# A change to a kernel

A Trainium2 kernel in raw Bass. Each change is traced through the code before it is run; then its result is given, and at the end why.

## The inputs

From the reference program:

~~~python
D_MODEL = 1024
BATCH = 1
SEQ = 256
DEPTH = 2
MEM_LEN = 256
EPS = 1e-6
SB_HEADS = 8
SB_HEAD_DIM = 64
SB_WIDTH = SB_HEADS * SB_HEAD_DIM
SB_BLOCK = 128
GLA_HEADS = 4
GLA_DK = 64
GLA_DV = 128
GLA_KW = GLA_HEADS * GLA_DK
GLA_VW = GLA_HEADS * GLA_DV
GLA_GATE_RANK = 16
GLA_GATE_TAU = 16.0
GLA_CHUNK = 64
CA_HEADS = 4
CA_HEAD_DIM = 128
CA_WIDTH = CA_HEADS * CA_HEAD_DIM
N_BRANCH = 3
IN_SPLITS = (SB_WIDTH, SB_WIDTH, SB_WIDTH, GLA_KW, GLA_KW, GLA_VW, GLA_GATE_RANK, GLA_VW, CA_WIDTH, N_BRANCH * D_MODEL)
IN_WIDTH = 3 * SB_WIDTH + 2 * GLA_KW + 2 * GLA_VW + GLA_GATE_RANK + CA_WIDTH + N_BRANCH * D_MODEL
D_FF = 2816
N_EXPERTS = 8
TOP_K = 2
D_FF_EXPERT = 3584
N_DENSE = (DEPTH + 1) // 2
N_MOE = DEPTH // 2
kernel_name = 'hybrid_sb_gla_memxattn_moe_trunk'
_drawn_inputs = setup_inputs
def setup_inputs(seed: int = 0) -> dict:
    key = jax.random.key(seed)
    ks = jax.random.split(key, 24)
    f32 = jnp.float32
    L = DEPTH
    def nrm(k, shape, fan_in):
        return jax.random.normal(k, shape, f32) * (fan_in ** -0.5)
    def gain(k, shape):
        return 1.0 + 0.1 * jax.random.normal(k, shape, f32)
    return {
        'x': jax.random.normal(ks[0], (BATCH, SEQ, D_MODEL), f32),
        'mem': jax.random.normal(ks[1], (BATCH, MEM_LEN, D_MODEL), f32),
        'mix_norm_g': gain(ks[2], (L, D_MODEL)),
        'w_in': nrm(ks[3], (L, D_MODEL, IN_WIDTH), D_MODEL),
        'sb_q_g': gain(ks[4], (L, SB_HEAD_DIM)),
        'sb_k_g': gain(ks[5], (L, SB_HEAD_DIM)),
        'gla_a_up': nrm(ks[6], (L, GLA_GATE_RANK, GLA_KW), GLA_GATE_RANK),
        'gla_a_b': 0.1 * jax.random.normal(ks[7], (L, GLA_KW), f32),
        'gla_o_g': gain(ks[8], (L, GLA_DV)),
        'ca_q_g': gain(ks[9], (L, CA_HEAD_DIM)),
        'ca_k_g': gain(ks[10], (L, CA_HEAD_DIM)),
        'mem_norm_g': gain(ks[11], (L, D_MODEL)),
        'w_mem_kv': nrm(ks[12], (L, D_MODEL, 2 * CA_WIDTH), D_MODEL),
        'w_br_sb': nrm(ks[13], (L, SB_WIDTH, D_MODEL), SB_WIDTH),
        'w_br_gla': nrm(ks[14], (L, GLA_VW, D_MODEL), GLA_VW),
        'w_br_ca': nrm(ks[15], (L, CA_WIDTH, D_MODEL), CA_WIDTH),
        'w_out': nrm(ks[16], (L, D_MODEL, D_MODEL), D_MODEL),
        'ffn_norm_g': gain(ks[17], (L, D_MODEL)),
        'ff_w_gate_up': nrm(ks[18], (N_DENSE, D_MODEL, 2 * D_FF), D_MODEL),
        'ff_w_down': nrm(ks[19], (N_DENSE, D_FF, D_MODEL), D_FF),
        'moe_w_router': nrm(ks[20], (N_MOE, D_MODEL, N_EXPERTS), D_MODEL),
        'moe_w_gate_up': nrm(ks[21], (N_MOE, N_EXPERTS, D_MODEL, 2 * D_FF_EXPERT), D_MODEL),
        'moe_w_down': nrm(ks[22], (N_MOE, N_EXPERTS, D_FF_EXPERT, D_MODEL), D_FF_EXPERT),
    }
def setup_inputs(seed=0):
    import zlib
    import numpy as np
    out = dict(_drawn_inputs(seed))
    spreads = {}
    factors = {'ca_q_g': 2.844}
    for name, (base, spread) in spreads.items():
        noise = np.random.default_rng([zlib.crc32(name.encode()), seed]).standard_normal(out[name].shape)
        drawn = base * np.exp(spread * noise) if base else spread * noise
        out[name] = __import__('jax').numpy.asarray(drawn.astype(out[name].dtype))
    for name, factor in factors.items():
        out[name] = (out[name] * factor).astype(out[name].dtype)
    return out
~~~

## The kernel

This version passes the check below. Parts that the changes do not touch are left out, as marked.

~~~python
from contextlib import ExitStack
import concourse.bass as bass
from concourse import mybir
F32 = mybir.dt.float32
F32R = mybir.dt.float32r
I32 = mybir.dt.int32
U32 = mybir.dt.uint32
ALU = mybir.AluOpType
ACT = mybir.ActivationFunctionType
AX = mybir.AxisListType
P = 128
SEQ, DM, MEM = 256, 1024, 256
NT = SEQ // P
# ... lines 14 to 16 left out
BW = 512
SB_HEADS, SB_DH = 8, 64
GLA_HEADS, GLA_DK, GLA_DV, GLA_CHUNK, GATE_RANK, GATE_TAU = 4, 64, 128, 64, 16, 16.0
CA_HEADS, CA_DH = 4, 128
# ... lines 21 to 33 left out
EXP_RAW, LOAD = 21, 3
# ... lines 35 to 38 left out
FF_BLOCKS = [(c, min(BW, D_FF - c)) for c in range(0, D_FF, BW)]
FF_PARTS = [FF_BLOCKS[:3], FF_BLOCKS[3:]]
FF_KT = 3 * BW // P
STEP = [(c, min(DM, D_EXP - c)) for c in range(0, D_EXP, DM)]
STEPS = len(STEP)
GU = [KT * 2 * w // EXP_SLAB for _, w in STEP]
DN = [w // P * DM // EXP_SLAB for _, w in STEP]
EXP_SLABS = sum(GU) + sum(DN)
SINGLE_SLOTS = 2
SINGLE = SINGLE_SLOTS * EXP_SLABS
# ... lines 49 to 54 stand in the diff
TURN = (EXP_RAW - SINGLE) % FIRST_RAW
def blocks_of(i):
    return BLOCKS_AT[i] if type(i) is int and i < len(BLOCKS_AT) else FEW_BLOCKS
def column(n):
    return slice(n, n + 1) if type(n) is int else bass.ds(n, 1)
def is_first(i):
    return type(i) is int and i == 0
WIDE_BLOCKS, FEW_BLOCKS = 3, 2
CAP, FEW = WIDE_BLOCKS * LANE, FEW_BLOCKS * LANE
BLOCKS_AT = (3, 2, 3, 2, 3, 3, 2)
FEW_SLOTS = EXPERTS - BLOCKS_AT.count(WIDE_BLOCKS)
RANK_OF_SLOT = (0, 1, 5, 2, 6, 7, 3, 4)
OVER = 6
# ... lines 68 to 86 left out
def product_table(w_in, w_mem_kv, w_br, w_out, ff_gu, ff_down):
    table = []
    def add(name, layer, kind, lhs, slabs, width, banks, taker):
        p = Product(name, layer, kind, lhs, slabs, width, banks, taker)
        p.first = sum(len(q.slabs) for q in table)
        p.end = p.first + len(slabs)
        p.before = [q for q in table if q.banks & banks][-3:]
# ... lines 94 to 98 left out
    def cols(name, layer, w, c, width, lhs, taker, pair=None):
# ... lines 100 to 108 left out
        add(name, layer, "cols", lhs, slabs, width, pairs[pair], taker)
    def rows(name, layer, w, r, n, lhs, banks):
        slabs = [w[r + P * k:r + P * (k + 1), :] for k in range(n)]
        add(name, layer, "rows", lhs, slabs, DM, banks, "rows")
    for l in range(LAYERS):
        cols("mem_k", l, w_mem_kv[l], 0, BW, "xt0", "act")
        for name, c in (("sb_q", C_SBQ), ("sb_k", C_SBK), ("sb_v", C_SBV)):
            cols(name, l, w_in[l], c, BW, "xt1", "act")
        cols("mem_v", l, w_mem_kv[l], BW, BW, "xt0", "act")
# ... lines 118 to 125 left out
        if l == 0:
            for part in FF_PARTS:
                for c, width in part:
                    cols("ff_gate", l, ff_gu, c, width, "xt0", "act", 0)
                    cols("ff_up", l, ff_gu, D_FF + c, width, "xt0", "dve", 1)
                rows("ff_down", l, ff_down, part[0][0], sum(x[1] for x in part) // P, "ht", four)
    [p for p in table if p.name == "ff_gate"][0].set_groups([GROUP], {0})
    return table
def trunk(nc, x_in, mem_in, mix_norm_g, w_in, sb_q_g, sb_k_g, gla_a_up, gla_a_b, gla_o_g, ca_q_g,
# ... lines 135 to 143 left out
    with ExitStack() as ctx:
        def sb(name, shape, dt=F32):
            return ctx.enter_context(nc.sbuf_tensor(name, shape, dt))
        def sem(name):
            return ctx.enter_context(nc.semaphore(name))
        xs = sb("xs", [P, NT, DM])
        head_gains = sb("head_gains", [P, LAYERS, 5])
        ms = sb("ms", [P, 8])
        rstd = sb("rstd", [P, 8])
        hms, hrs = sb("hms", [P, 16]), sb("hrs", [P, 16])
        half = sb("half", [P, 16])
        nms, nrstd = sb("nms", [P, NT]), sb("nrstd", [P, NT])
        mem_rstd = sb("mem_rstd", [P, NT])
        ident = sb("ident", [P, P])
        neg_tri = sb("neg_tri", [P, P])
        neg_one = sb("neg_one", [P, P])
        rev_tri = sb("rev_tri", [P, P])
        slot_i = sb("slot_i", [1, 1 + EXPERTS + OVER], I32)
        topu = sb("topu", [P, NT, EXPERTS], U32)
        route_w = sb("route_w", [P, KT, EXPERTS])
        route_g = sb("route_g", [P, KT])
        hn = sb("hn", [P, NT, DM])
        with ExitStack() as trunk_only:
            def early(name, shape, dt=F32):
                return trunk_only.enter_context(nc.sbuf_tensor(name, shape, dt))
            qT = early("qT", [P, 4, SEQ])
            kT = early("kT", [P, 4, SEQ])
# ... lines 171 to 176 left out
            cqT = early("cqT", [P, CA_HEADS, SEQ])
# ... lines 178 to 186 left out
            xt0 = early("xt0", [P, 2, KT, SEQ], F32R)
            tri = early("tri", [P, 2, P], F32R)
            a_up = early("a_up", [BIAS + 1, LAYERS, GLA_HEADS * GLA_DK])
            gaT = early("gaT", [BIAS + 1, SEQ])
            cum_tri = early("cum_tri", [P, P])
        exp_raw = sb("exp_raw", [P, EXP_RAW, EXP_SLAB])
        yf = sb("yf", [P, 2, WIDE_BLOCKS * OUT], F32R)
        hs = sb("hs", [P, WIDE_BLOCKS * STEP[0][1] // LANES])
# ... lines 195 to 201 stand in the diff
        route_s = hf[:, 1, 512:768].rearrange("p (t c) -> p t c", t=NT)
        route_pick = small[:, 0:EXPERTS]
        exp_slots = [exp_raw[:, n, :] for n in range(EXP_RAW)] + [exp_extra[:, :]]
        route_x = exp_raw[:, 19, :].rearrange("p (t k c) -> p t k c", t=NT, k=KT)
# ... lines 206 to 208 left out
        ht = r1[:, 0:2 * FF_KT * SEQ].rearrange("p (s k t) -> p s k t", s=2, k=FF_KT)
# ... lines 210 to 222 left out
        ecT, einvT = view(1024, 2, SEQ), view(1536, 2, SEQ)
        erev, kend = view(2048, NT, 256), view(2560, NT, 256)
        qdT, kiT = view(3072, 2, SEQ), view(3584, 2, SEQ)
# ... lines 226 to 229 left out
        pT = view(2048, NT, CA_HEADS, SEQ)
        utri, ones = neg_tri, neg_one
        iota_c = rev_tri
        def sm(a, *dims):
# ... lines 234 to 236 left out
            v = small[:, a:a + n]
# ... lines 238 to 240 left out
        picks = small[:, 32:64].rearrange("p (c t e) -> p c t e", c=2, t=NT)
# ... lines 242 to 246 left out
        count, key, rank, cap, few = (sm(240 + 8 * i, E) for i in range(5))
        base = sm(288, OVER)
        pos, comb = sm(296, NT, E), sm(312, NT, E)
        ahead_of = sm(328, E, E)
# ... lines 251 to 257 stand in the diff
        raw_ready = [sem(f"raw_ready{i}") for i in range(RAW)]
        hi_ready, lo_ready, slab_used = sem("hi_ready"), sem("lo_ready"), sem("slab_used")
        taken = {"act": sem("act_took"), "dve": sem("dve_took"), "rows": sem("tile_took")}
        tile_done, left_done = sem("tile_done"), sem("left_done")
        side_ready, side_free = sem("side_ready"), sem("side_free")
# ... lines 263 to 307 left out
        def place(i, j):
            n = i * EXP_SLABS + j if type(i) is int else SINGLE
            return PLACES[(n + TURN) % FIRST_RAW if n < SINGLE else j % EXP_RAW]
# ... lines 311 to 321 left out
        def token_column(i, b):
            if is_first(i):
                return (b + 1) * BW
            return DM + (BW if type(i) is int and i == 1 else 0) + b * OUT
        def banks_before(i):
            known = min(i, len(BLOCKS_AT)) if type(i) is int else len(BLOCKS_AT)
# ... lines 328 to 341 stand in the diff
            return w_raw[:, j % RAW, :]
        def by_rows(a):
            return a.rearrange("p (k c) -> p k c", k=KT)
        def stacked(s):
# ... lines 346 to 351 left out
        def in_order(side_work, product, alone):
# ... lines 353 to 364 left out
            for p in table:
# ... lines 366 to 371 left out
                elif p.name in ("branch0", "branch1", "branch2"):
                    finish({"branch0": "sb", "branch1": "gla", "branch2": "ca"}[p.name])
# ... lines 374 to 384 left out
        def side_names(p):
            return {"mem_k": ["head"], "sb_q": ["head"], "sb_k": ["head"], "ca_q": ["head"],
                    "sb_v": ["sb"], "gla_r": ["gla", "ca"], "ff_up": ["ff"]}.get(p.name, [])
        NORMED = ("mem_k", "sb_q", "sb_k", "ca_q")
        def split_slabs(p, splits_until, side, take, edge):
            for g, group in enumerate(p.groups):
                s = p.first + group[0] + 1 + AHEAD
                splits_until(s)
                if g not in p.by_tile:
                    side()
                    continue
                if g == 0:
                    edge("first")
# ... lines 398 to 443 left out
        def hidden_tile(p):
            c = [q for q in table if q.name == "ff_up"].index(p)
            part = [x for x in FF_PARTS if FF_BLOCKS[c] in x][0]
            return (FF_BLOCKS[c][0] - part[0][0]) // P
        @block.sync
        def _(sp):
# ... lines 450 to 504 left out
            def expert_slabs(e, i):
                end = EXP_SLABS if type(i) is int else END
                for j in range(0, end, LOAD):
                    sp.wait_ge(slab_used, i * EXP_SLABS + (PRE + j + LOAD - EXP_RAW))
                    n, at = j % EXP_RAW, place(i, j)
# ... lines 510 to 518 left out
            first = first_slabs()
            for s, src in enumerate(flat):
                if s == 2:
                    sp.dma_start(xs[:, :, :], tokens).then_inc(x_loaded, 16)
# ... lines 523 to 550 left out
            for t in range(NT):
                sp.wait_ge(added, slots * NT + (t + 1))
                sp.dma_start(result[:, t, :], xs[:, t, :]).then_inc(stored, 16)
            sp.wait_ge(stored, NT * 16)
        @block.gpsimd
        def _(pool):
            steps = 0
            def link(ins):
                nonlocal steps
                steps += 1
                ins.then_inc(pool_step, 1)
                pool.wait_ge(pool_step, steps)
# ... lines 563 to 652 left out
            def sb_work(l):
                for c in range(SB_HEADS // 2):
                    k = 4 * l + c
                    pool.wait_ge(sb_uu, k + 1)
                    link(pool.affine_select(out=sb_u[:, :, 0:P], in_=sb_u[:, :, 0:P],
                                            compare_op=ALU.is_gt, fill=0.0, base=0,
                                            pattern=[[0, 2], [1, P]], channel_multiplier=-1))
                    pool.affine_select(out=sb_u[:, :, SEQ:SEQ + P], in_=sb_u[:, :, SEQ:SEQ + P],
                                       compare_op=ALU.is_gt, fill=0.0, base=0,
                                       pattern=[[0, 2], [1, P]], channel_multiplier=-1)\
# ... lines 663 to 668 left out
                    link(pool.affine_select(out=sb_w[:, :, 0:P], in_=sb_w[:, :, 0:P],
                                            compare_op=ALU.is_gt, fill=0.0, base=0,
                                            pattern=[[0, 2], [1, P]], channel_multiplier=-1))
                    pool.affine_select(out=sb_w[:, :, SEQ:SEQ + P], in_=sb_w[:, :, SEQ:SEQ + P],
                                       compare_op=ALU.is_gt, fill=0.0, base=0,
                                       pattern=[[0, 2], [1, P]], channel_multiplier=-1)\
# ... lines 675 to 679 left out
            def gla_work(l):
# ... lines 681 to 689 left out
                pool.affine_select(out=scT, in_=scT, compare_op=ALU.is_ge, fill=0.0, base=0,
                                   pattern=[[0, 8], [1, P]], channel_multiplier=-1)\
# ... lines 692 to 706 left out
            def side_work(p):
                l = p.layer
                for name in side_names(p):
                    yield name, (head_work() if name == "head" else sb_work(l) if name == "sb"
# ... lines 711 to 717 left out
            link(pool.tensor_tensor(route_pick, ident[:, 0:E], ident[:, LANE:LANE + E], ALU.add))
            for g in range(2, LANES):
                link(pool.tensor_tensor(route_pick, route_pick, ident[:, g * LANE:g * LANE + E],
                                        ALU.add))
            pool.tensor_tensor(route_pad[:, :, 0:E], route_w[:, :, :],
                               route_g[:, :].unsqueeze(2).broadcast_to([P, KT, E]), ALU.mult)\
                .then_inc(route_folded, 1)
            link(pool.memset(ones[:, :], 1.0))
            link(pool.memset(utri[:, :], 1.0))
            link(pool.affine_select(out=utri[:, :], in_=utri[:, :], compare_op=ALU.is_gt, fill=0.0,
                                    base=0, pattern=[[1, P]], channel_multiplier=-1))
# ... lines 729 to 735 stand in the diff
            link(pool.iota(order, pattern=[[1, OVER]], base=1, channel_multiplier=0,
                           allow_small_or_imprecise_dtypes=True))
            pool.iota(iota_e, pattern=[[1, E]], base=0, channel_multiplier=0,
                      allow_small_or_imprecise_dtypes=True).then_inc(r_const, 1)
            inverse_root()
        @block.scalar
        def _(act):
            steps = 0
            def link(ins):
                nonlocal steps
                steps += 1
                ins.then_inc(act_step, 1)
                act.wait_ge(act_step, steps)
# ... lines 749 to 769 left out
            def square(src, t, last=False):
                if last and t == 0:
                    act.wait_ge(turn_lo, turns)
                elif last:
                    act.wait_ge(route_act, 1)
                    act.wait_ge(route_dve, 1)
                dump = ps[:, (1 - t) * DM:(2 - t) * DM] if last else gates[:, t, :]
# ... lines 777 to 838 left out
            def bank(p, t):
# ... lines 840 to 843 left out
            def product(p, side, finish):
# ... lines 845 to 867 left out
                if p.name == "gla_a":
                    at = min(p.banks) * BW
# ... lines 870 to 901 left out
            def sb_work(l):
                for c in range(SB_HEADS // 2):
# ... lines 904 to 926 left out
                    act.activation(ot[0][:, 0, c, :], ps[:, 0:SEQ], ACT.Copy).then_inc(sb_hi, 1)
# ... lines 928 to 1032 left out
            def expert(i, blocks, blocks_ago, blocks_next):
# ... lines 1034 to 1036 left out
                for s in range(STEPS):
                    used += GU[s]
                    act.wait_ge(slab_used, used)
                    if s > 0 or not is_first(i):
                        act.wait_ge(e_turned, i * STEPS + s)
# ... lines 1042 to 1055 left out
        def _(dve):
            steps = 0
            def link(ins):
                nonlocal steps
                steps += 1
                ins.then_inc(dve_step, 1)
                dve.wait_ge(dve_step, steps)
# ... lines 1063 to 1082 left out
            def mean_square(t):
                dve.wait_ge(norm_sq, norms + t + 1)
                dve.tensor_scalar(nms[:, t:t + 1], nms[:, t:t + 1], 1.0 / DM, EPS, ALU.mult,
                                  ALU.add).then_inc(norm_ms, 1)
# ... lines 1087 to 1179 left out
            def take(p, t):
# ... lines 1181 to 1187 left out
                if last_out(p) and t == NT - 1:
                    dve.wait_ge(left_done, 1)
                    dve.tensor_tensor(xs[:, t, LEFT], pa[:, t * DM:t * DM + BW],
                                      xs[:, t, LEFT], ALU.add).then_inc(route_sum, 1)
# ... lines 1192 to 1196 left out
                    dve.tensor_tensor(xs[:, t, RIGHT], pa[:, t * DM + BW:(t + 1) * DM],
                                      xs[:, t, RIGHT], ALU.add).then_inc(route_sum, 1)
# ... lines 1199 to 1202 left out
                if p.name == "out" and t == NT - 1:
# ... lines 1204 to 1206 left out
                    dve.tensor_tensor(xs[:, t, RIGHT], pa[:, t * DM + BW:(t + 1) * DM],
                                      xs[:, t, RIGHT], ALU.add).then_inc(taken["rows"], 1)
# ... lines 1209 to 1253 left out
            def mean_squares(n, dh, ms):
# ... lines 1255 to 1261 left out
                dve.tensor_scalar(ms[:, 0:NT * n], ms[:, 0:NT * n], 1.0 / dh, EPS, ALU.mult,
                                  ALU.add).then_inc(head_ms, 1)
# ... lines 1264 to 1291 left out
            def sb_work(l):
                for c in range(SB_HEADS // 2):
# ... lines 1294 to 1297 left out
                    dve.scalar_tensor_tensor(out=sb_u, in0=z, scalar=0.0, in1=sb_e, op0=ALU.max,
                                             op1=ALU.add).then_inc(sb_uu, 1)
# ... lines 1300 to 1320 left out
            def gla_work(l):
# ... lines 1322 to 1336 left out
                for t in range(NT):
                    v = ps[:, t * BW:(t + 1) * BW].rearrange("p (a b t) -> p a b t", a=2, b=2)
                    cols = slice(t * P, (t + 1) * P)
# ... lines 1340 to 1347 left out
                for c in range(3):
# ... lines 1349 to 1353 left out
                    last = (c + 1) * GLA_CHUNK - 1
# ... lines 1355 to 1375 left out
                dve.tensor_tensor(go, go, gr[:, :, :], ALU.mult).then_inc(gla_scaled, 1)
# ... lines 1377 to 1380 left out
                for t in range(NT):
                    cols = slice(t * P, (t + 1) * P)
# ... lines 1383 to 1391 left out
            def ca_work(l):
# ... lines 1393 to 1405 left out
                dve.tensor_tensor(probs, probs, rstd[:, 0:n].unsqueeze(2).broadcast_to([P, n, MEM]),
                                  ALU.mult).then_inc(ca_scaled, 1)
# ... lines 1408 to 1427 left out
            def ff_work(width, k0):
# ... lines 1429 to 1432 left out
                for t in range(NT):
                    cols = slice(t * P, (t + 1) * P)
# ... lines 1435 to 1466 left out
            dve.tensor_tensor(assign, pick1, pick2, ALU.add).then_inc(r_assign, 1)
# ... lines 1468 to 1478 left out
            def turn_tokens(i, blocks):
                for n, part in enumerate(token_banks(i, blocks)):
                    at, w = token_column(i, part[0]), len(part) * OUT
# ... lines 1482 to 1487 left out
            dve.tensor_tensor(wd, wd, nrstd[:, :], ALU.mult).then_inc(r_gap, 1)
            def slot_tables():
# ... lines 1490 to 1492 left out
                link(dve.scalar_tensor_tensor(out=key, in0=count, scalar=float(E), in1=iota_e,
                                              op0=ALU.mult, op1=ALU.add))
# ... lines 1495 to 1498 left out
                link(dve.tensor_reduce(rank, ahead_of, AX.X, ALU.add))
                link(dve.tensor_scalar(few, rank, 1.0, None, ALU.is_ge))
                link(dve.scalar_tensor_tensor(out=few, in0=rank, scalar=float(FEW_SLOTS), in1=few,
                                              op0=ALU.is_le, op1=ALU.mult))
                link(dve.tensor_scalar(cap, few, float(FEW - CAP), float(CAP), ALU.mult, ALU.add))
                link(dve.tensor_tensor(excess, count, cap, ALU.subtract))
                link(dve.tensor_scalar(over, excess, 0.0, None, ALU.is_gt))
                for n in range(1, -(-(SEQ - FEW) // FEW)):
                    link(dve.scalar_tensor_tensor(out=over, in0=excess, scalar=float(n * FEW),
                                                  in1=over, op0=ALU.is_gt, op1=ALU.add))
                link(dve.tensor_tensor_scan(oidx, over, ozero, 0.0, ALU.add, ALU.add))
                link(dve.tensor_scalar(slotf[:, 0:1], oidx[:, E - 1:E], float(E), None, ALU.add))
# ... lines 1511 to 1519 left out
                link(dve.tensor_tensor(spare, spare, mtmp[:, 0:OVER, :], ALU.mult))
                link(dve.tensor_tensor(mtmp, mk, iota_e.unsqueeze(1).broadcast_to(every_slot),
                                       ALU.mult))
                link(dve.tensor_reduce(slotf[:, 1:1 + SLOTS], mtmp, AX.X, ALU.add))
                dve.tensor_copy(slot_i[0:1, :], slotf[0:1, :]).then_inc(r_table, 1)
                dve.wait_ge(r_wd, 1)
                link(dve.tensor_scalar(w1, wd, 1.0, None, ALU.add))
                link(dve.reciprocal(w1, w1))
                link(dve.tensor_tensor(w2, w1, wd, ALU.mult))
                link(dve.tensor_tensor(pick1, pick1, w1.unsqueeze(2).broadcast_to([P, NT, E]),
                                       ALU.mult))
                link(dve.tensor_tensor(pick2, pick2, w2.unsqueeze(2).broadcast_to([P, NT, E]),
                                       ALU.mult))
                link(dve.tensor_tensor(comb, pick1, pick2, ALU.add))
                link(dve.tensor_scalar(start_at, before, 1.0, float(-FEW), ALU.add, ALU.mult))
                link(dve.tensor_tensor(start_at, start_at, cap, ALU.add))
                link(dve.tensor_tensor(mtmp[:, 0:OVER, :], spare,
                                       start_at.unsqueeze(1).broadcast_to(three), ALU.mult))
                link(dve.tensor_reduce(base, mtmp[:, 0:OVER, :], AX.X, ALU.add))
                link(dve.scalar_tensor_tensor(out=base, in0=order, scalar=float(FEW), in1=base,
                                              op0=ALU.mult, op1=ALU.add))
                for t in range(NT):
                    link(dve.tensor_tensor(mtmp, mk, pos[:, t:t + 1, :].broadcast_to(every_slot),
                                           ALU.mult))
                    link(dve.tensor_reduce(slot_pos[:, t, 0:SLOTS], mtmp, AX.X, ALU.add))
                    link(dve.tensor_tensor(slot_pos[:, t, E:SLOTS], slot_pos[:, t, E:SLOTS], base,
                                           ALU.subtract))
                    link(dve.tensor_tensor(mtmp, mk, comb[:, t:t + 1, :].broadcast_to(every_slot),
                                           ALU.mult))
                    link(dve.tensor_reduce(slot_comb[:, t, 1:1 + SLOTS], mtmp, AX.X, ALU.add))
                name_positions(0)
                dve.wait_ge(pos_ready, 1)
                name_tokens(1)
            def name_tokens(i):
                for t in range(NT):
                    dve.tensor_scalar(sel[:, t, :], iota_c[:, 0:CAP], slot_pos[:, t, column(i)],
                                      None, ALU.is_equal).then_inc(sel_ready, 1)
            def name_positions(i):
                dve.tensor_copy(pos_now.unsqueeze(2), slot_pos[:, :, column(i)])\
                    .then_inc(pos_ready, 1)
            by_lane = ps[:, :].rearrange("p (g t c) -> p g t c", g=LANES, t=NT)
            xs_lane = xs[:, :, :].rearrange("p t (g c) -> p t g c", g=LANES)
            def add_slot(i):
                dve.wait_ge(scattered, i)
                for t in range(NT):
                    dve.scalar_tensor_tensor(out=xs_lane[:, t], in0=by_lane[:, :, t, :],
                                             scalar=slot_comb[:, t, column(i)],
                                             in1=xs_lane[:, t], op0=ALU.mult, op1=ALU.add)\
# ... lines 1568 to 1574 stand in the diff
                name_positions(i + 1)
                if not is_first(i):
                    name_tokens(i + 1)
            def output_lo(n, blocks):
                dve.wait_ge(y_hi, n)
                dve.tensor_tensor(yf[:, 1, 0:blocks * OUT], ps[:, 0:blocks * OUT],
                                  yf[:, 0, 0:blocks * OUT].bitcast(F32), ALU.subtract)\
                    .then_inc(y_ready, 1)
            def expert(i, blocks, blocks_ago, blocks_next):
# ... lines 1584 to 1586 left out
                for s in range(STEPS):
# ... lines 1588 to 1591 left out
                    dve.wait_ge(e_silu, i * STEPS + (s + 1))
                    dve.tensor_tensor(hidden_rows(s, blocks), gate_up(s, 1, blocks),
                                      hidden_rows(s, blocks), ALU.mult).then_inc(e_h, 1)
                    dve.wait_ge(e_h, i * STEPS + (s + 1))
                    n = blocks * lanes_wide(s)
                    dve.transpose(hf[:, s % 2, 0:n], hs[:, 0:n]).then_inc(e_turned, 1)
# ... lines 1598 to 1604 left out
            dve.wait_ge(r_table, 1)
            slots = dve.value_load(slot_i[0:1, 0:1], min_val=EXPERTS, max_val=SLOTS)
            for i in range(1, len(BLOCKS_AT)):
                expert(i, blocks_of(i), blocks_of(i - 1), blocks_of(i + 1))
            with dve.Fori(len(BLOCKS_AT), slots) as i:
# ... lines 1610 to 1620 stand in the diff
            frees = 0
            def enter():
                nonlocal frees
                if frees:
# ... lines 1625 to 1628 left out
            def turn_tokens(normed, banks, t, first=False):
# ... lines 1630 to 1635 left out
                src = start_x[t] if first else hn[:, t, :]
# ... lines 1637 to 1641 left out
            def idle_turns(n, bank):
                for _ in range(n):
                    pe.matmul(pa[:, bank * BW:bank * BW + P], ident[:, :], ident[:, :], start=True,
# ... lines 1645 to 1709 left out
            def product(p, side, finish):
# ... lines 1711 to 1730 left out
                def multiply(n, tiles):
# ... lines 1732 to 1743 left out
                    for kk in range(per):
                        k = n * per + kk
                        for t in tiles:
                            hi, lo = (lhs[:, h, k, t * P:(t + 1) * P] for h in range(2))
                            for c in range(0, p.width, BW):
                                w = min(BW, p.width - c)
                                at = kk * p.width + c
# ... lines 1751 to 1757 left out
                def multiply_halves(group, t):
                    for c in range(2):
                        for i, n in enumerate(group):
                            s = p.first + n
                            hi, lo = (lhs[:, h, n, t * P:(t + 1) * P] for h in range(2))
                            at = slice(c * BW, (c + 1) * BW)
# ... lines 1764 to 1774 left out
                for g, group in enumerate(p.groups):
# ... lines 1776 to 1781 left out
                    for t in range(NT):
# ... lines 1783 to 1789 left out
                        for i, n in enumerate(group):
                            ins = multiply(n, [t])
                            last = n == group[-1]
# ... lines 1793 to 1824 left out
            def mm(dst, a, b, start, stop):
                return pe.matmul(dst, a, b, start=start, stop=stop, skip_group_check=True)
# ... lines 1827 to 1865 left out
            def gla_work(l):
# ... lines 1867 to 1895 left out
                for b in range(2):
                    for t in range(NT):
                        for h in range(2):
                            r = slice(h * GLA_DK, (h + 1) * GLA_DK)
                            cols = slice(t * P, (t + 1) * P)
                            at = (2 + h) * BW + (b * NT + t) * P
                            mm(ps[:, at:at + P], kiT[r, b, cols], qdT[r, b, cols],
                               b == 0 and t == 0, True)
                for c in range(3):
                    t, r = c // 2, slice((c % 2) * GLA_CHUNK, (c % 2 + 1) * GLA_CHUNK)
                    for b in range(2):
                        for h in range(2):
                            head = 2 * b + h
                            at = (c % 2) * BW + (c // 2) * 256 + b * GLA_DV
# ... lines 1910 to 1919 left out
                for b in range(2):
                    for t in range(NT):
                        for h in range(2):
                            head, at = 2 * b + h, h * BW + (b * NT + t) * P
                            mm(ps[:, at:at + P], scT[:, h * 4 + b * NT + t, :],
                               gv[:, t, head * GLA_DV:(head + 1) * GLA_DV], b == 0 and t == 0, False)
                for b in range(2):
                    for c in range(1, 4):
                        for h in range(2):
                            r = slice(h * GLA_DK, (h + 1) * GLA_DK)
                            o = slice((c % 2) * GLA_CHUNK, (c % 2 + 1) * GLA_CHUNK)
                            at = h * BW + (b * NT + c // 2) * P
# ... lines 1932 to 1946 left out
            def ca_work(l):
# ... lines 1948 to 1950 left out
                for t in range(NT):
                    for h in range(CA_HEADS):
                        at = (t * CA_HEADS + h) * MEM
# ... lines 1954 to 1963 left out
                for m in range(NT):
                    for t in range(NT):
                        for h in range(CA_HEADS):
                            at = m * 2 * BW + h * SEQ + t * P
# ... lines 1968 to 1976 left out
                for h in range(CA_HEADS):
                    for m in range(NT):
                        ins = mm(ps[:, h * SEQ:(h + 1) * SEQ], cv[:, m, h * CA_DH:(h + 1) * CA_DH],
# ... lines 1980 to 1993 left out
            def side_work(p):
                l = p.layer
                for name in side_names(p):
                    yield name, (head_work() if name == "head" else sb_work(l) if name == "sb"
# ... lines 1998 to 2017 left out
            mm(pa[:, BW:BW + NT * E], utri[:, :], assign.rearrange("p t e -> p (t e)"), True, False)
            mm(pa[:, BW + E:BW + 2 * E], ones[:, :], assign[:, 0, :], False, True)\
                .then_inc(route_pos, 1)
            mm(pa[:, 3 * BW:3 * BW + E], ones[:, :], assign[:, 0, :], True, False)
            mm(pa[:, 3 * BW:3 * BW + E], ones[:, :], assign[:, 1, :], False, True)\
                .then_inc(route_count, 1)
            idle_passes(1, 2)
            def gather(n, blocks):
                ends = [part[-1] for part in token_banks(n, blocks)]
                for b in range(blocks):
                    at = token_column(n, b)
                    for t in range(NT):
                        if b == 0:
                            pe.wait_ge(sel_ready, n * NT + (t + 1))
                        for g in range(LANES):
                            ins = mm(lane(ps, g)[:, at:at + OUT],
                                     sel[:, t, b * LANE:(b + 1) * LANE],
                                     hn[:, t, g * OUT:(g + 1) * OUT],
                                     at % BW == 0 and t == 0, t == NT - 1)
                    if b in ends:
                        ins.then_inc(gathered, 1)
            gather(0, blocks_of(0))
            def scatter_slot(n, blocks):
# ... lines 2041 to 2063 stand in the diff
                    pe.wait_ge(added, i * NT + NT)
                pe.wait_ge(pos_ready, i + 1)
                for t in range(NT):
                    ins = mm(ps[:, DM + t * P:DM + (t + 1) * P],
                             pos_now[:, t:t + 1].broadcast_to([P, P]), ident[:, :], t == 0, True)
                ins.then_inc(selt_turned, 1)
            def expert(i, blocks, blocks_ago, blocks_next):
                j = 0
                def gate_and_up(s, part):
                    nonlocal j
                    w = 2 * lanes_wide(s)
                    n = KT // GU[s]
                    banks = token_banks(i, blocks)
                    for q in part:
                        wait_slab(pe, i, j)
                        for kk in range(n):
                            k = q * n + kk
                            for b in range(blocks):
                                for m, bank in enumerate(banks):
                                    if s == 0 and k == 0 and b == bank[0]:
                                        pe.wait_ge(x_ready, banks_before(i) + (m + 1))
                                for g in range(LANES):
                                    c = kk * LANES * w + g * w
                                    ins = mm(lane(pa, g)[:, b * BW:b * BW + w],
                                             xf[:, (b * KT + k) * LANE:(b * KT + k + 1) * LANE],
                                             exp_slots[place(i, j)][:, c:c + w],
                                             k == 0, k == KT - 1)
                        ins.then_inc(slab_used, 1)
                        j += 1
# ... lines 2093 to 2113 stand in the diff
                if is_first(i):
                    turn_choice(i)
                    gather(1, blocks_next)
                else:
                    scatter_slot(i, blocks_ago)
                pe.wait_ge(e_h, i * STEPS + 1)
# ... lines 2120 to 2124 left out
                for s in range(2, STEPS):
                    if s == STEPS - 1 and not is_first(i):
                        pe.wait_ge(selt_ready, i + 1)
                        gather(i + 1, blocks_next)
                    pe.wait_ge(e_h, i * STEPS + s)
                    gate_and_up(s, range(GU[s]))
                    if s < STEPS - 1:
                        down(s - 1, range(DN[s - 1]))
                down(STEPS - 2, range(DN[STEPS - 2]))
                down(STEPS - 1, range(DN[STEPS - 1]))
# ... lines 2135 to 2139 left out
            with pe.Fori(len(BLOCKS_AT), slots) as i:
                expert(i, FEW_BLOCKS, FEW_BLOCKS, FEW_BLOCKS)
# ... lines 2142 to 2144 left out
            for t, bank in enumerate((ps, pa)):
                scatter_last(t, bank).then_inc(tail_scattered, 1)
# ... lines 2147 to 2149 left out
def expert_slabs_in_order(gate_up, down):
# ... lines 2151 to 2159 left out
    def gate_and_up(s):
        c, w = STEP[s]
        both = gate_up.reshape(EXPERTS, LANES, KT, LANE, 2, D_EXP)[:, :, :, :, :, c:c + w]
        both = both.transpose(0, 2, 1, 3, 4, 5)
        both = both.reshape(EXPERTS, KT, P, 2, LANES, w // LANES).transpose(0, 1, 2, 4, 3, 5)
        put(both.reshape(EXPERTS, KT, P, 2 * w))
    def rows_of_down(s):
        c, w = STEP[s]
        rows = down[:, c:c + w].reshape(EXPERTS, LANES, w // P, LANE, DM)
        put(rows.transpose(0, 2, 1, 3, 4).reshape(EXPERTS, w // P, P, DM))
    for s in range(STEPS):
# ... lines 2171 to 2173 left out
    rows_of_down(STEPS - 1)
# ... lines 2175 to 2195 left out
~~~

## The check

Each version is built for the chip and then run in the instruction-level simulator with its race detector on. The run must end, and the outputs must be finite and agree with the reference within bounds. A version can fail by a data race, a semaphore race, a deadlock, NaN or inf, wrong values, a read of memory that it has not written, or a refusal by the build. The simulator fills memory that was never written with NaN and refuses most reads of bytes that still belong to an earlier tile. The race detector takes semaphore waits and drains, with what follows from them, as order. Queue order serves between TensorE's matmuls and transposes, except in the row-tile case below; on another engine it does not order a compute instruction's write after an earlier compute instruction's read, whatever the distance. It also counts as data races, when nothing orders them, two engines on one PSUM bank and 32-partition quadrant, reads included; two matmuls from different row tiles of one tiling mode into one bank and quadrant; and two Pool instructions in which different Q7 cores both read or both write the same 16 partitions, the cores being counted from each operand's start partition. A wait on an engine's compute instruction covers its earlier compute instructions. Most reads of SBUF or PSUM bytes last written under another tensor's name are refused, padding included.

## Change 1, to the kernel above

~~~diff
--- before.py
+++ after.py
@@ -49,6 +49,7 @@
 END = EXP_SLABS - 2 * LOAD
 HT = DM // P
 LANE, LANES = 32, 4
+PAIR, HALVES = 2 * LANE, 2
 OUT = DM // LANES
 HT_END = STEP[-1][1] // P
 assert EXP_SLABS % EXP_RAW == 0 and EXP_RAW % LOAD == 0
@@ -195,7 +196,7 @@
         xf = sb("xf", [P, WIDE_BLOCKS * OUT])
         hf = sb("hf", [P, 2, WIDE_BLOCKS * STEP[0][1] // LANES])
         sel = sb("sel", [P, NT, CAP])
-        selT = sb("selT", [P, WIDE_BLOCKS, SEQ], F32R)
+        selT = sb("selT", [P, 2, SEQ], F32R)
         small = sb("small", [P, 768])
         exp_extra = sb("exp_extra", [P, EXP_SLAB])
         route_pad = hf[:, 1, 256:512].rearrange("p (k c) -> p k c", c=LANE)
@@ -251,7 +252,7 @@
         slot_pos, slot_comb = sm(400, NT, SLOTS + 1), sm(432, NT, SLOTS + 1)
         before, excess, start_at = sm(464, E), sm(472, E), sm(480, E)
         mk, mtmp = sm(496, SLOTS, E), sm(608, SLOTS, E)
-        pos_now, row_no = small[:, 744:744 + NT], small[:, 748:748 + WIDE_BLOCKS]
+        pos_now, row_no = small[:, 744:744 + NT], small[:, 748:750]
         iota_e, rank_of_slot, order = sm(720, E), sm(728, E), sm(736, OVER)
         pa = ctx.enter_context(nc.psum_tensor("pa", [P, 4 * BW], F32))
         ps = ctx.enter_context(nc.psum_tensor("ps", [P, 4 * BW], F32))
@@ -328,14 +329,15 @@
             return sum(len(token_banks(n, b)) for n, b in enumerate(BLOCKS_AT[:known])) + (i - known)
         def lanes_wide(s):
             return STEP[s][1] // LANES
-        def hidden_chunks(s):
-            return lanes_wide(s) // LANE
         def gate_up(s, h, blocks):
             w = lanes_wide(s)
-            return pa[:, 0:blocks * BW].rearrange("p (b c) -> p b c", c=BW)[:, :, h * w:(h + 1) * w]
+            return pa[:, 0:blocks * BW].rearrange("p (b c) -> p b c", c=BW)[:, :, h * w:(h + 1) * w]\
+                .rearrange("p b (k c) -> p b k c", c=LANE)
         def hidden_rows(s, blocks):
             w = lanes_wide(s)
-            return hs[:, 0:blocks * w].rearrange("p (b c) -> p b c", c=w)
+            return hs[:, 0:blocks * w].rearrange("p (k b c) -> p b k c", b=blocks, c=LANE)
+        def half_rows(a, h):
+            return a[h * PAIR:(h + 1) * PAIR]
         def lane(a, g):
             return a[g * LANE:(g + 1) * LANE]
         def raw_slot(j):
@@ -729,7 +731,8 @@
             link(pool.iota(iota_c[:, :], pattern=[[1, P]], base=1, channel_multiplier=0,
                            allow_small_or_imprecise_dtypes=True))
             for g in range(LANES):
-                link(pool.iota(lane(row_no, g), pattern=[[LANE, WIDE_BLOCKS]], base=1,
+                link(pool.iota(lane(row_no, g), pattern=[[PAIR - g % 2 * LANE, 2]],
+                               base=1 + g % 2 * LANE,
                                channel_multiplier=1, allow_small_or_imprecise_dtypes=True))
             for n, r in enumerate(RANK_OF_SLOT):
                 link(pool.memset(rank_of_slot[:, n:n + 1], float(r)))
@@ -1568,7 +1571,7 @@
                         .then_inc(added, 1)
             def choose(i, blocks):
                 dve.wait_ge(selt_turned, i + 1)
-                for b in range(blocks):
+                for b in range(blocks - 1):
                     ins = dve.tensor_scalar(selT[:, b, :], ps[:, DM:DM + SEQ], row_no[:, b:b + 1],
                                             None, ALU.is_equal)
                 ins.then_inc(selt_ready, 1)
@@ -1610,11 +1613,9 @@
                 expert(i, FEW_BLOCKS, FEW_BLOCKS, FEW_BLOCKS)
             for t, bank in enumerate((ps, pa)):
                 dve.wait_ge(tail_scattered, t + 1)
-                dve.scalar_tensor_tensor(out=xs_lane[:, t],
-                                         in0=bank[:, :].rearrange("p (g c) -> p g c", g=LANES)
-                                         [:, :, 0:OUT],
+                dve.scalar_tensor_tensor(out=xs[:, t, :], in0=bank[:, 0:DM],
                                          scalar=slot_comb[:, t, column(slots)],
-                                         in1=xs_lane[:, t], op0=ALU.mult, op1=ALU.add)\
+                                         in1=xs[:, t, :], op0=ALU.mult, op1=ALU.add)\
                     .then_inc(added, 1)
         @block.tensor
         def _(pe):
@@ -2041,23 +2042,25 @@
                 pe.wait_ge(selt_ready, n)
                 pe.wait_ge(y_ready, n)
                 for t in range(NT):
-                    for b in range(blocks):
-                        for part in range(2):
-                            for g in range(LANES):
-                                c = g * BW + t * OUT
-                                ins = mm(ps[:, c:c + OUT],
-                                         lane(selT, g)[:, b, t * P:(t + 1) * P],
-                                         lane(yf, g)[:, part, b * OUT:(b + 1) * OUT],
-                                         b == 0 and part == 0 and t == 0,
-                                         b == blocks - 1 and part == 1)
+                    cols, at = slice(t * P, (t + 1) * P), t * OUT
+                    for part in range(2):
+                        for g in (0, 2, 1, 3):
+                            n = g % 2 * OUT
+                            ins = mm(ps[:, g * BW + at:g * BW + at + OUT],
+                                     half_rows(selT, g // 2)[:, 0, cols],
+                                     half_rows(yf, g // 2)[:, part, n:n + OUT],
+                                     part == 0 and t == 0, part == 1 and blocks == 2)
+                    for part in range(2 if blocks > 2 else 0):
+                        for g in range(LANES):
+                            ins = mm(ps[:, g * BW + at:g * BW + at + OUT],
+                                     lane(selT, g)[:, 1, cols],
+                                     lane(yf, g)[:, part, BW:BW + OUT], False, part == 1)
                 ins.then_inc(scattered, 1)
             def scatter_last(t, bank):
-                for b in range(FEW_BLOCKS):
-                    for g in range(LANES):
-                        ins = mm(bank[:, g * BW:g * BW + OUT],
-                                 lane(selT, g)[:, b, t * P:(t + 1) * P].bitcast(F32),
-                                 lane(hs, g)[:, b * OUT:(b + 1) * OUT], b == 0,
-                                 b == FEW_BLOCKS - 1)
+                for h in range(HALVES):
+                    ins = mm(bank[:, h * BW:(h + 1) * BW],
+                             half_rows(selT, h)[:, 0, t * P:(t + 1) * P].bitcast(F32),
+                             half_rows(hs, h)[:, 0:BW], True, True)
                 return ins
             def turn_choice(i):
                 if not is_first(i):
@@ -2093,21 +2096,24 @@
                 def down(s, part):
                     nonlocal j
                     pe.wait_ge(e_turned, i * STEPS + (s + 1))
-                    chunks = hidden_chunks(s)
                     n = EXP_SLAB // DM
                     for q in part:
                         wait_slab(pe, i, j)
                         for kk in range(n):
                             k = q * n + kk
-                            for b in range(blocks):
-                                for g in range(LANES):
-                                    c = kk * DM + g * OUT
-                                    ins = mm(lane(ps, g)[:, b * OUT:(b + 1) * OUT],
-                                             hf[:, s % 2, (b * chunks + k) * LANE:
-                                                (b * chunks + k + 1) * LANE],
-                                             exp_slots[place(i, j)][:, c:c + OUT],
-                                             s == 0 and k == 0 and b * OUT % BW == 0,
-                                             s == STEPS - 1 and k == HT_END - 1)
+                            first, last = s == 0 and k == 0, s == STEPS - 1 and k == HT_END - 1
+                            at = k * blocks * LANE
+                            hidden = hf[:, s % 2, at:at + blocks * LANE]
+                            for h in range(HALVES):
+                                c = kk * DM + h * BW
+                                ins = mm(half_rows(ps, h)[:, 0:BW], hidden[:, 0:PAIR],
+                                         exp_slots[place(i, j)][:, c:c + BW], first, last)
+                            if blocks == 2:
+                                continue
+                            for g in range(LANES):
+                                c = kk * DM + g * OUT
+                                ins = mm(lane(ps, g)[:, BW:BW + OUT], hidden[:, PAIR:],
+                                         exp_slots[place(i, j)][:, c:c + OUT], first, last)
                         ins.then_inc(slab_used, 1)
                         j += 1
                 gate_and_up(0, range(GU[0]))
~~~

### Trace

1. The hunks.
- `PAIR, HALVES = 64, 2`: new constants.
- `selT` shrinks from [P, 3, 256] to [P, 2, 256].
- `row_no` shrinks to `small[:, 748:750]`.
- `hidden_chunks` is removed. `gate_up` becomes 4-D `p b k c`. `hidden_rows` now stores `hs` in `(k b c)` order. `half_rows` is added.
- The `row_no` iota gets a new pattern and base per lane.
- `choose` writes `blocks - 1` planes of `selT`.
- The tail add reads `bank[:, 0:DM]` into `xs[:, t, :]`.
- `scatter_slot`: K=64 matmuls into `ps` banks 0 to 3, then K=32 matmuls when blocks is 3.
- `scatter_last`: two K=64 matmuls with N=512 into banks 0 and 1.
- `down`: two M=64, N=512 matmuls into `ps` bank 0, then four M=32 matmuls into bank 1.

Constants: OUT = 256, BW = 512, STEP widths 1024, 1024, 1024, 512, so `lanes_wide` is 256 or 128 and HT_END = 4.

2. Hidden layout. Is `hf` read as it is written? `hidden_rows` puts (b, k, c) at column `(k*blocks + b)*32 + c`. `dve.transpose(hf[:, s % 2, 0:n], hs[:, 0:n])` turns 32×32 blocks in place, so that block holds features on partitions and the tokens of block b on columns. `down` takes `at = k * blocks * LANE`. With blocks = 3, s = 0: k = 0 gives columns 0:96 and k = 7 gives 672:768 = n. With blocks = 2, s = 3: k = 3 gives 192:256 = n. `hidden[:, 0:PAIR]` is tokens 0 to 63 and `hidden[:, PAIR:]` tokens 64 to 95. Both views have shape [P, b, k, 32], so gate and hidden elements pair up. The ScalarE silu lines (1042 to 1055) are left out.

3. `down` output. For half h, `half_rows(ps, h)[:, 0:BW]` is partitions 64h to 64h+63, bank 0, holding token r and features h·512 to h·512+511, from `c = kk * DM + h * BW`. N = 512 is one bank, and the start partitions 0 and 64 are legal column tiles. Do the start flags clear each other? By the Trainium skill, "PSUM — Partial Sum Buffer", a first matmul clears bits over its bank and only the quadrants it writes. Half 0 clears bank 0 in quadrants 0 and 1, half 1 in quadrants 2 and 3, and lane g clears bank 1 in quadrant g. The regions are disjoint. K = 128 throughout, so a single row tile writes. `ins.then_inc(slab_used, 1)` stands outside the kk loop, so the `continue` leaves one increment per slab, on the last matmul issued.

4. Copy to `yf`. `output_lo` reads `ps[:, 0:blocks * OUT]`: 0:512 for two blocks, all written by the halves, and 0:768 for three, with 512:768 written by the four lanes. No unwritten column is read. The matching hi copy is left out.

5. `row_no`. Value = base + local partition + step·j. `iota_c` has base 1, so positions count from 1.
- g = 0, 2: pattern [[64, 2]], base 1: column 0 is 1..32, column 1 is 65..96.
- g = 1, 3: pattern [[32, 2]], base 33: column 0 is 33..64, column 1 is 65..96.

Column 0 thus numbers each 64-row half 1..64, and column 1 numbers each lane 65..96, as steps 2 and 3 place the tokens. Each iota still writes its own 32 partitions behind `link`.

6. `choose`. blocks = 2 writes plane 0 only, and blocks = 3 writes planes 0 and 1; `ins` is bound in both cases. Plane 1 is read only under `range(2 if blocks > 2 else 0)`. `scatter_slot(i, blocks_ago)` waits `selt_ready >= n`, and `choose(i, blocks)` is awaited as `i + 1`, so slot i−1 is scattered with its own block count. The call of `choose` is left out. `selt_ready` still gains one per call.

7. `scatter_slot` values. g = 0: half 0, `yf` columns 0:256, features 0..255, bank 0. g = 2: half 1, n = 0, features 512..767, bank 2. g = 1: features 256..511, bank 1. g = 3: features 768..1023, bank 3. `by_lane[:, :, t, :]` reads column g·512 + t·256, which matches `g * BW + at`. The name `n` is rebound only after both waits have used it. The start flag is set at t = 0, part 0, once per bank over all 128 partitions. At t = 1 the bits on columns 256:512 are clear, so part 0 overwrites and part 1 adds. The third block adds with `False`.

8. `scatter_slot` row tiles. Do two row tiles of one tiling mode write one bank? In the 64-row matmuls, banks 0 and 1 come from row tile 0 and banks 2 and 3 from row tile 64, for both t. In the 32-row matmuls, bank g comes from row tile 32g alone. Within each mode every bank has one row tile. Across modes: bank 0 has rows 0:64 then 0:32; bank 1 has 0:64 then 32:64; bank 2 has 64:128 then 64:96; bank 3 has 64:128 then 96:128. Banks 1 and 3 are written from tiles with different start rows, without a semaphore. The explicit bank rule of the check names one tiling mode, and these pairs are in two modes. The 32-row tile also lies inside the 64-row tile's rows. The Trainium skill, "TensorE: Matmul & The Clock Gate", states that matmuls start and end in program order. It does not say what a change of tiling mode orders. The general clause that queue order fails "across row tiles" leaves some doubt for three-block slots such as slot 0.

9. `scatter_last` and the tail add. h = 0: rows 0:64, bank 0; h = 1: rows 64:128, bank 1, so the two row tiles use separate banks. `hs` is 768 wide, and `half_rows(hs, h)[:, 0:BW]` needs 512 columns, the same `FEW_BLOCKS * OUT` that the old loop read. The copy into `hs` is left out. The result at column h·512 + c is feature h·512 + c, so `bank[:, 0:DM]` aligns with `xs[:, t, :]`. t = 0 uses `ps` and t = 1 uses `pa`, so the DVE read after `tail_scattered >= 1` does not meet the second pair of matmuls. `tail_scattered` rides on the last matmul, which covers the first. One tensor input is in PSUM. The banks written are a subset of the former four.

10. Waits and space. The removed loops held no waits; `e_turned`, `wait_slab`, `selt_ready` and `y_ready` remain. `down` touches `ps` bank 0, plus bank 1 only for three blocks, as before, so `turn_choice` at column DM (bank 2) is unaffected. SBUF use falls by 1 KiB per partition.

11. Weighing. Layouts, numbering, start flags and semaphore counts agree in steps 2 to 7, 9 and 10. No fault is certain. The riskiest new access is the third-block write `lane(selT, g)[:, 1, cols]` into banks 1 and 3 after a 64-row matmul. It is closed by the operand choice `half_rows(selT, g // 2)`, which gives each bank one row tile per mode and contains the 32-row tile, under the check's "one tiling mode" wording. If the detector treats these as different row tiles, a data race would come first. The forecast is a pass.

Verdict before the run: it passes the check (chance of passing: 72 in 100).

### Result

The version passed the check. It also gave the right result on a Trainium2 chip.

## Why change 1 passed

A near version failed with a data race:

~~~text
PsumBankConflict: PSUM bank conflict (core 0): PE WRITE(ps) and the earlier PE WRITE(ps) both use PSUM bank 4, partitions 0-31, and nothing orders them: the earlier instruction is PE instruction #4061 and engine PE is only synchronized with PE instructions through #3992. PSUM collision: two Tensor Engine matmuls from different row tiles (stationary operands at SBUF partitions 0 and 32, tiling mode 32x128) write the same PSUM bank quadrant (partitions 0-127 and 0-127) without ordering. The PE array runs different row tiles of one tiling mode concurrently; on trn2 this is NRT error 1004 (PSUM_COLLISION) at 4 or more fp32 columns per matmul and silently wrong sums at 1-2 columns.
[cut]
~~~

From that version to this one:

~~~diff
--- before.py
+++ after.py
@@ -1561,10 +1561,12 @@
                 dve.tensor_copy(pos_now.unsqueeze(2), slot_pos[:, :, column(i)])\
                     .then_inc(pos_ready, 1)
+            by_lane = ps[:, :].rearrange("p (g t c) -> p g t c", g=LANES, t=NT)
+            xs_lane = xs[:, :, :].rearrange("p t (g c) -> p t g c", g=LANES)
             def add_slot(i):
                 dve.wait_ge(scattered, i)
                 for t in range(NT):
-                    dve.scalar_tensor_tensor(out=xs[:, t, :], in0=ps[:, t * DM:(t + 1) * DM],
+                    dve.scalar_tensor_tensor(out=xs_lane[:, t], in0=by_lane[:, :, t, :],
                                              scalar=slot_comb[:, t, column(i)],
-                                             in1=xs[:, t, :], op0=ALU.mult, op1=ALU.add)\
+                                             in1=xs_lane[:, t], op0=ALU.mult, op1=ALU.add)\
                         .then_inc(added, 1)
             def choose(i, blocks):
@@ -2041,17 +2043,16 @@
                 pe.wait_ge(y_ready, n)
                 for t in range(NT):
-                    cols = slice(t * P, (t + 1) * P)
+                    cols, at = slice(t * P, (t + 1) * P), t * OUT
                     for part in range(2):
-                        for h in range(HALVES):
-                            ins = mm(ps[:, t * DM + h * BW:t * DM + (h + 1) * BW],
-                                     half_rows(selT, h)[:, 0, cols],
-                                     half_rows(yf, h)[:, part, 0:BW], part == 0,
-                                     part == 1 and blocks == 2)
-                    if blocks == 2:
-                        continue
-                    for part in range(2):
+                        for g in (0, 2, 1, 3):
+                            n = g % 2 * OUT
+                            ins = mm(ps[:, g * BW + at:g * BW + at + OUT],
+                                     half_rows(selT, g // 2)[:, 0, cols],
+                                     half_rows(yf, g // 2)[:, part, n:n + OUT],
+                                     part == 0 and t == 0, part == 1 and blocks == 2)
+                    for part in range(2 if blocks > 2 else 0):
                         for g in range(LANES):
-                            c = t * DM + g * OUT
-                            ins = mm(ps[:, c:c + OUT], lane(selT, g)[:, 1, cols],
+                            ins = mm(ps[:, g * BW + at:g * BW + at + OUT],
+                                     lane(selT, g)[:, 1, cols],
                                      lane(yf, g)[:, part, BW:BW + OUT], False, part == 1)
                 ins.then_inc(scattered, 1)
~~~

The scatter of the third block is the fragile place. Its four 32-row matmuls take stationary operands `lane(selT, g)[:, 1, cols]` from partitions 0, 32, 64 and 96, four row tiles of one tiling mode. The rule, stated in the message and in the Trainium skill, "PSUM — Partial Sum Buffer", is that such tiles run concurrently and must not write one bank and quadrant unordered.

The passing version writes `ps[:, g * BW + at:g * BW + at + OUT]` with `at = t * OUT`. Lane g stays in columns g·512 to g·512+511 for both t, so each bank has one 32-row tile. `half_rows(selT, g // 2)` does the same for the 64-row matmuls: row tile 0 writes the first two banks of `ps`, row tile 64 the last two.

The near version used `c = t * DM + g * OUT`. At t = 0, lane 0 wrote columns 0:256 and lane 1 columns 256:512, one 512-column bank, each over partitions 0 to 127. That fits the message: stationary operands "at SBUF partitions 0 and 32, tiling mode 32x128". Bank 4 is likely the first bank of `ps`, allocated after the four of `pa`.

The bank-per-lane layout needs the strided `by_lane` view in `add_slot`, whose column g·512 + t·256 matches the write.

The trace in hindsight. Step 8 decided it: each bank has one row tile per tiling mode, from `g * BW + at` and `half_rows(selT, g // 2)`. Its open doubt, a 32-row write after a 64-row write into banks 1 and 3, is settled for the checker: slot 0 has three blocks and no race was raised. The chip run also gave the right result, which is one run and not a general rule on mode changes.

Steps 2, 4, 6 and 9 rested partly on left-out lines: the silu, the hi copy, the call of `choose` and the copy into `hs`. The correct values show that those lines fit the new layout.

To carry over. When a change regroups matmuls whose stationary operands start at different partitions, compute the PSUM bank of every output column range and check that each bank and quadrant is written by one row tile per tiling mode, unless a wait or an explicit drain orders the writes.
